# A change to a kernel

A Trainium2 kernel in Tile for eight cores. Each change is traced through the code before it is run; then its result is given, and at the end why.

## The inputs

From the reference program:

~~~python
D_MODEL = 1024
BATCH = 1
SEQ = 512
DEPTH = 1
HEAD_DIM = 64
A_HEADS = 6
A_PATTERNS = ((128, 1), (512, 4), (2048, 16))
A_BLOCK = 128
B_HEADS = 4
B_KEY_DIM = 128
B_VAL_DIM = 64
B_CHUNK = 64
C_HEADS = 6
C_BLOCK = 256
C_TOPK = 3
C_QCHUNK = 32
N_BUCKETS = 32
MAX_DISTANCE = 2048
D_FF = 2816
CONV_WIDTH = 3
PLE_DIM = 256
EPS = 1e-6
NEG_BIG = -1e30
A_WIDTH = A_HEADS * HEAD_DIM
B_QK_WIDTH = B_HEADS * B_KEY_DIM
B_V_WIDTH = B_HEADS * B_VAL_DIM
C_WIDTH = C_HEADS * HEAD_DIM
MIX_WIDTH = A_WIDTH + B_V_WIDTH + C_WIDTH
IN_SPLIT_SIZES = (A_WIDTH, A_WIDTH, A_WIDTH, B_QK_WIDTH, B_QK_WIDTH, B_V_WIDTH, B_V_WIDTH, C_WIDTH, C_WIDTH, C_WIDTH)
IN_WIDTH = sum(IN_SPLIT_SIZES)
kernel_name = 'hybrid_dilated_hgrn2_moba_convffn'
_drawn_inputs = setup_float32
def setup_float32(seed: int = 0) -> dict:
    key = jax.random.key(0)
    ks = jax.random.split(key, 17)
    f32 = jnp.float32
    def nrm(k, shape, scale):
        return jax.random.normal(k, shape, f32) * scale
    def gain(k, shape):
        return 1.0 + 0.02 * jax.random.normal(k, shape, f32)
    return {
        'x': nrm(ks[0], (BATCH, SEQ, D_MODEL), 1.0),
        'p': nrm(ks[1], (DEPTH, BATCH, SEQ, PLE_DIM), 1.0),
        'rel_bias': nrm(ks[2], (A_HEADS + C_HEADS, N_BUCKETS), 0.5),
        'norm_mix': gain(ks[3], (DEPTH, D_MODEL)),
        'w_in': nrm(ks[4], (DEPTH, D_MODEL, IN_WIDTH), D_MODEL ** -0.5),
        'w_out': nrm(ks[5], (DEPTH, MIX_WIDTH, D_MODEL), MIX_WIDTH ** -0.5),
        'lower_bounds': nrm(ks[6], (DEPTH, B_QK_WIDTH), 0.1),
        'hgrn_gnorm': gain(ks[7], (DEPTH, B_VAL_DIM)),
        'norm_ffn': gain(ks[8], (DEPTH, D_MODEL)),
        'w_up': nrm(ks[9], (DEPTH, D_MODEL, 2 * D_FF), D_MODEL ** -0.5),
        'conv_w': nrm(ks[10], (DEPTH, CONV_WIDTH, 2 * D_FF), CONV_WIDTH ** -0.5),
        'conv_b': nrm(ks[11], (DEPTH, 2 * D_FF), 0.01),
        'w_down': nrm(ks[12], (DEPTH, D_FF, D_MODEL), D_FF ** -0.5),
        'norm_ple': gain(ks[13], (DEPTH, D_MODEL)),
        'w_pe': nrm(ks[14], (DEPTH, PLE_DIM, D_MODEL), PLE_DIM ** -0.5),
        'w_pg': nrm(ks[15], (DEPTH, D_MODEL, D_MODEL), D_MODEL ** -0.5),
        'norm_final': gain(ks[16], (D_MODEL,)),
    }
def setup_float32(seed=0):
    import zlib
    import numpy as np
    out = dict(_drawn_inputs(seed))
    spreads = {}
    factors = {'norm_mix': 6.067,
     'hgrn_gnorm': 8.0,
     'norm_ffn': 15.294,
     'conv_b': 29.46,
     'norm_ple': 200.0,
     'norm_final': 23.335,
     'w_pg': 22.928,
     'p': 8.0,
     'w_pe': 8.0}
    for name, (base, spread) in spreads.items():
        noise = np.random.default_rng([zlib.crc32(name.encode()), seed]).standard_normal(out[name].shape)
        drawn = base * np.exp(spread * noise) if base else spread * noise
        out[name] = __import__('jax').numpy.asarray(drawn.astype(out[name].dtype))
    for name, factor in factors.items():
        out[name] = (out[name] * factor).astype(out[name].dtype)
    return out
def setup_inputs():
    return {k: jnp.asarray(v).astype(jnp.bfloat16) for k, v in setup_float32(0).items()}
~~~

## The kernel

This version passes the check below. Parts that the changes do not touch are left out, as marked.

~~~python
import math
import numpy as np
import concourse.bass as bass
from concourse import mybir
from concourse.replica_groups import get_cc_xor_peer_info
dt = mybir.dt
A = mybir.AluOpType
F = mybir.ActivationFunctionType
AX = mybir.AxisListType
BF, FH, F32 = dt.bfloat16, dt.float16, dt.float32
GROUPS = [list(range(8))]
EPS = 1e-6
NEG = -1e30
LEVELS = (64, 32, 16, 8, 4, 2, 1)
NL = len(LEVELS)
def input_shard_spec():
    return {"w_down": (None, ("core_a", "core_b", "hbm"), None)}
def _bf16_bits(a):
    u = np.asarray(a, np.float32).view(np.uint32)
    return ((u + 0x7FFF + ((u >> 16) & 1)) >> 16).astype(np.uint16)
def _bf16_round(a):
    return (_bf16_bits(a).astype(np.uint32) << 16).view(np.float32)
def _bucket(d):
    d = np.maximum(d, 0)
    df = np.maximum(d, 16).astype(np.float32)
    large = 16 + (np.log(df / np.float32(16)) / np.float32(math.log(128)) * np.float32(16)).astype(np.int32)
    return np.where(d < 16, d, np.minimum(large, 31))
# ... lines 28 to 30 left out
    ones = np.ones((128, 128), np.float16)
# ... lines 32 to 46 left out
    u_in = (t[:, None] <= t[None]).astype(np.float16)
    u_gt = (t[:, None] > t[None]).astype(np.float16)
    flip = ident[:, ::-1]
# ... lines 50 to 64 left out
        add = np.zeros(640, np.float32)
        if v == 0:
            add = np.log(np.maximum(cnt[dd], 1)).astype(np.float32)
        add[bad] = 0
        hi = _bf16_round(add)
        mid = _bf16_round(add - hi)
        lo = _bf16_round(add - hi - mid)
# ... lines 72 to 76 left out
def kernel(tc, ins, outs):
# ... lines 78 to 96 left out
    act_h256 = nc.scalar.snap(act_half * 256)
    act_t = [nc.scalar.snap(act_half * 2), nc.scalar.snap((1 - act_half) * 2)]
    with (
# ... lines 100 to 102 left out
        tc.tile_pool(name="dr", bufs=1, space=bass.MemoryType.DRAM) as dr,
    ):
        def ps(dtype=F32, n=512):
            return pp.tile([128, n], dtype, name="ps", tag="ps", bufs=4)
        def pa(dtype=F32, n=512):
            return pp.tile([128, n], dtype, name="pa", tag="pa", bufs=3)
        def po(dtype=F32, n=512):
            return pp.tile([128, n], dtype, name="po", tag="po", bufs=1)
        hx_send = [sb.tile([128, 4, 64], FH, name=f"hx_send{i}") for i in range(2)]
        hx = [sb.tile([128, 8, 4, 64], FH, name=f"hx{i}") for i in range(2)]
        s_send = sb.tile([128, 64], FH, name="s_send")
        s_recv = sb.tile([128, 8, 64], FH, name="s_recv")
        mix_send = sb.tile([128, 2, 8, 32], FH, name="mix_send")
        mix_recv = sb.tile([128, 8, 2, 32], FH, name="mix_recv")
        h2_send = [sb.tile([128, 4, 64], FH, name=f"h2_send{i}") for i in range(2)]
        h2_recv = [sb.tile([128, 8, 4, 64], FH, name=f"h2_recv{i}") for i in range(2)]
        y_send = [sb.tile([128, 8, 2, 2, 32], BF, name=f"y_send{i}") for i in range(4)]
        y_recv = [sb.tile([128, 8, 128], BF, name=f"y_recv{i}") for i in range(4)]
        o_send = sb.tile([64, 2, 512], BF, name="o_send")
        o_recv = sb.tile([128, 8, 512], BF, name="o_recv")
        xo = sb.tile([64, 1024], BF, name="xo")
        nc.sync.dma_start(out=xo[:], in_=x_d.rearrange("(a r) d -> a r d", a=2)[:, bass.ds(nc.sync.snap(pid * 32), 32), :])
        prm = sb.tile([64, 128], BF, name="prm")
        nc.gpsimd.memset(prm[:], 0.0)
        prm1 = sb.tile([9, 128], BF, name="prm1")
        nc.gpsimd.memset(prm1[:], 0.0)
        idb = sb.tile([128, 256], BF, name="idb")
        nc.gpsimd.dma_start(out=idb[:].bitcast(dt.uint16), in_=idb_d[:, :])
        c16 = sb.tile([128, c16_np.shape[1]], FH, name="c16")
        wB = sb.tile([128, 8, 384], BF, name="wB")
        wA = sb.tile([128, 8, 3, 2, 64], BF, name="wA")
        rb = sb.tile([35, 2], BF, name="rb")
        oh = sb.tile([35, 2, 640], BF, name="oh")
        flag = sb.tile([128, 1], F32, name="flag")
        def wcols(off, n):
            return w_in[:, bass.ds(off, n)].rearrange("(k p) c -> p k c", p=128)
        identb, onesb = idb[:, 0:128], idb[:, 128:256]
        ident, ones = c16[:, 0:128], c16[:, 128:256]
        u_in, u_gt = c16[:, 256:384], c16[:, 384:512]
# ... lines 142 to 144 left out
        flip = c16[:, 3136:3264]
        nc.scalar.preload_act_table_set("natural_log_exp_and_others")
        epsc = sb.tile([128, 1], F32, name="epsc")
        nc.vector.memset(epsc[:], EPS)
        nc.vector.memset(rb[:], 1.0)
        zero2 = sb.tile([128, 128], FH, name="zero2")
        nc.vector.memset(zero2[:], 0.0)
        nc.vector.memset(o_recv[:], 0.0)
        with nc.allow_non_contiguous_dma(reason="column slices"):
# ... lines 154 to 160 left out
            nc.sync.dma_start(out=wB[:, :, 320:384], in_=wcols(pair * 64 + 2432, 64))
            nc.gpsimd.dma_start(out=oh[:, 0, :].bitcast(dt.uint16).unsqueeze(1), in_=oh_d[:, bass.ds(nc.gpsimd.snap(gpid // 6), 1), :])
            nc.gpsimd.dma_start(out=oh[:, 1, :].bitcast(dt.uint16).unsqueeze(1), in_=oh_d[:, bass.ds(nc.gpsimd.snap(gpid % 2 + 2), 1), :])
        with (
            tc.collective(
# ... lines 166 to 170 left out
        ):
            def warm(n, wt=None):
                wt = wt or po()
                for _ in range(n):
                    nc.tensor.matmul(wt[:], ident, c16[:, 0:512], start=True, stop=True)
            junk = wk.tile([64, 2, 512], BF, name="junk", bufs=1)
            ssq = wk.tile([64, 4], F32, name="ssq", bufs=1)
            nc.scalar.activation(junk[:, 0], xo[:, 0:512], F.Square, accum_out=ssq[:, 0:1])
            nc.vector.tensor_tensor_reduce(junk[:, 1], xo[:, 512:1024], xo[:, 512:1024], scale=1.0 / 1024, scalar=EPS, op0=A.mult, op1=A.add, accum_out=ssq[:, 1:2])
            nc.scalar.activation(ssq[:, 3:4], ssq[:, 0:1], F.Ln, scale=1.0 / 1024, bias=ssq[:, 1:2])
            nc.scalar.activation(ssq[:, 3:4], ssq[:, 3:4], F.Exp, scale=-0.5)
            gp = ps(BF, 1024)
            nc.tensor.transpose(gp[:, 0:9], prm1[:], identb[0:9, 0:9])
            xs = wk.tile([64, 1024], FH, name="xs", bufs=1)
            tps = []
            for i in range(2):
                sl = slice(i * 512, (i + 1) * 512)
                nc.vector.tensor_scalar(xs[:, sl], xo[:, sl], ssq[:, 3:4], None, op0=A.mult)
                tp = ps(FH, 1024)
                for k in range(4):
                    nc.tensor.transpose(tp[:, k * 64:(k + 1) * 64], xs[:, i * 512 + k * 128:i * 512 + (k + 1) * 128], ident[0:64, 0:64])
                tps.append(tp)
            gmix = sb.tile([128, 9], F32, name="gmix")
            nc.vector.tensor_copy(gmix[:], gp[:, 0:9])
            for i in range(2):
                nc.vector.tensor_tensor(
                    hx_send[i][:], tps[i][:, 0:256].rearrange("p (k c) -> p k c", c=64),
                    gmix[:, 4 * i:4 * i + 4].unsqueeze(2).to_broadcast([128, 4, 64]), A.mult)
                inc = cc.remote_dma_broadcast_einops(hx[i][:], hx_send[i][:], remote_sem=cc.sems[i], repeat="R p k c -> S p R k c")
                cc.wait_inc(cc.sems[i], inc, acquire=[hx[i][:]])
            nc.vector.memset(wB[0:1, 0, 128:129], 0.0)
            line = wk.tile([1, 2, 640], F32, name="line", bufs=1)
            line_d = dr.tile([1, 1280], F32, name="line_d")
            bias = sb.tile([128, 2, 512], F32, name="bias")
            for i in range(2):
                for j in range(2):
                    lp = ps()
                    nc.tensor.matmul(lp[0:1, 0:320], rb[:, i:i + 1], oh[:, i, j * 320:(j + 1) * 320], start=True, stop=True)
                    nc.scalar.activation(line[:, i, j * 320:(j + 1) * 320], lp[0:1, 0:320], F.Copy)
            warm(2)
            zp = ps()
            gq = pa()
            nc.tensor.matmul(zp[:, 0:256], zero2[:], c16[:, 0:256], start=True, stop=False, skip_group_check=True)
            nc.tensor.matmul(gq[:], zero2[:], c16[:, 0:512], start=True, stop=False, skip_group_check=True)
            with nc.allow_non_contiguous_dma(reason="column slices"):
                nc.sync.dma_start(out=wB[:, :, 128:256], in_=wcols(pair * 128 + 1152, 128))
# ... lines 217 to 223 left out
                for i in range(2):
                    base = line_d[0:1, 640 * i:640 * i + 512]
                    src = bass.AP(tensor=base.tensor, offset=base.offset, ap=[[1, 128], [1, 512]])
                    nc.sync.dma_start(out=bias[:, i, :], in_=src)
                for j in (2,):
                    nc.sync.dma_start(out=wA[:, :, j, 1, :], in_=wcols(offH + 384 * j, 64))
                    nc.sync.dma_start(out=wA[:, :, j, 0, :], in_=wcols(offF + 384 * j, 64))
                nc.sync.dma_start(out=c16[:, 1408:], in_=c16_d[:, 1408:])
                nc.sync.dma_start(out=flag[:], in_=flag_d[bass.ds(half, 1), :].rearrange("o p -> p o"))
            wo = sb.tile([128, 4, 2, 1024], BF, name="wo")
            w_out = ins["w_out"][0]
            wo8 = wo[:].rearrange("p h a d -> p (h a) d")
            wu = sb.tile([128, 8, 2, 352], BF, name="wu")
            po_ = sb.tile([64, 256], BF, name="po_")
            wpe = sb.tile([128, 2, 1024], BF, name="wpe")
            wd = sb.tile([128, 3, 1024], BF, name="wd")
            wg = sb.tile([128, 8, 1024], BF, name="wg")
            def hold1():
# ... lines 242 to 248 left out
                for i, name in enumerate(("norm_ffn", "norm_ple", "norm_final")):
                    g_ = ins[name][:] if name == "norm_final" else ins[name][0]
                    nc.sync.dma_start(out=prm[8 + 8 * i:16 + 8 * i, :], in_=g_.rearrange("(k p) -> k p", p=128))
                cw = ins["conv_w"][0].rearrange("j (s c) -> s j c", s=2)
                cb = ins["conv_b"][0].rearrange("(s c) -> s c", s=2)
                off = nc.sync.snap(pid * 352)
                for s in range(2):
                    nc.sync.dma_start(out=prm[32 + 6 * s:38 + 6 * s, :], in_=cw[s][:, bass.ds(off, 256)].rearrange("j (i p) -> j i p", p=128))
                nc.sync.dma_start(out=prm[44:48, :], in_=cb[:, bass.ds(off, 256)].rearrange("s (i p) -> s i p", p=128))
                nc.sync.dma_start(out=prm[48:54, 0:96], in_=cw[:, :, bass.ds(off + 256, 96)])
                nc.sync.dma_start(out=prm[54:56, 0:96], in_=cb[:, bass.ds(off + 256, 96)])
            def load_up(s):
                nc.sync.dma_start(out=wu[:, :, s, :], in_=ins["w_up"][0][:, bass.ds(pid * 352 + 2816 * s, 352)].rearrange("(k p) c -> p k c", p=128))
            def hold2():
                nc.vector.memset(po_[0:1, 0:1], 0.0)
                nc.vector.memset(wu[0:1, 0, 1, 0:1], 0.0)
                for a in range(2):
                    nc.sync.dma_start(out=po_[a * 32:(a + 1) * 32, :], in_=ins["p"][0, 0][bass.ds(pid * 32 + 256 * a, 32), :])
                load_up(1)
                nc.sync.dma_start(out=wpe[:], in_=ins["w_pe"][0].rearrange("(k p) d -> p k d", p=128))
            def hold3():
                nc.vector.memset(wg[0:1, 0, 0:1], 0.0)
                nc.vector.memset(wd[0:1, 0, 0:1], 0.0)
                nc.sync.dma_start(out=wd[:, 0:2, :], in_=ins["w_down"][0][0:256, :].rearrange("(k p) d -> p k d", p=128))
                nc.sync.dma_start(out=wd[0:96, 2, :], in_=ins["w_down"][0][256:352, :])
                for k in range(4):
                    nc.sync.dma_start(out=wg[:, 2 * k:2 * k + 2, :], in_=ins["w_pg"][0][k * 256:(k + 1) * 256, :].rearrange("(k p) d -> p k d", p=128))
            def h_all(k):
                return hx[k // 4][:].rearrange("p r k (a t) -> p k a r t", a=2)[:, k % 4]
            hTo = sb.tile([128, 8, 256], FH, name="hTo")
            hTx = sb.tile([128, 8, 256], FH, name="hTx")
            for i in range(2):
                for eng, dst, off in ((nc.vector, hTo, dve_own), (nc.gpsimd, hTx, pool_other)):
                    eng.tensor_copy(
                        dst[:, 4 * i:4 * i + 4, :].rearrange("p k (r t) -> p k r t", t=32),
                        hx[i][:, :, :, bass.ds(off, 32)].rearrange("p r k t -> p k r t"))
            def h_own(k, u=None):
                return hTo[:, k, :] if u is None else hTo[:, k, u * 128:(u + 1) * 128]
            def h_tile(k, t):
                return (hTo if t < 2 else hTx)[:, k, (t % 2) * 128:(t % 2) * 128 + 128]
            z = wk.tile([128, 256], F32, name="z", tag="f256", bufs=6)
            az = wk.tile([128, 256], F32, name="az", tag="f256", bufs=6)
            def acc(out, lhsT, rhs, k):
                nc.tensor.matmul(out, lhsT, rhs, start=False, stop=k == 7, skip_group_check=True)
            def proj_f(ks):
                for u in range(2):
                    for k in ks:
                        acc(zp[:, u * 128:(u + 1) * 128], h_own(k, u), wB[:, k, 0:128], k)
            def proj_ig(ks):
                for k in ks:
                    acc(gq[:, 256:512], wB[:, k, 256:384], h_own(k), k)
            proj_f(range(4))
            proj_ig(range(2))
# ... lines 302 to 304 left out
            proj_ig(range(2, 8))
            ip = ps()
            for u in range(2):
                for k in range(8):
                    nc.tensor.matmul(ip[:, u * 64:(u + 1) * 64], h_own(k, u), wB[:, k, 256:320], start=k == 0, stop=k == 7)
            for k in range(8):
                acc(gq[:, 0:256], wB[:, k, 128:256], h_own(k), k)
            nc.scalar.activation(az[:], az[:], F.Exp, scale=-1.0)
            nc.scalar.activation(az[:], az[:], F.Ln, bias=1.0)
            lf = wk.tile([128, 256], F32, name="lf", tag="f256", bufs=6)
            nc.vector.scalar_tensor_tensor(lf[:], z[:], 0.0, az[:], op0=A.min, op1=A.subtract)
            kin = sb.tile([128, 256], FH, name="kin")
            lfh = sb.tile([128, 2, 128], FH, name="lfh")
            nc.vector.tensor_scalar(lfh[:].rearrange("p u k -> p (u k)"), lf[:], math.log(1e-30), None, op0=A.max)
            nc.vector.tensor_sub(z[:], lf[:], z[:])
            sg = wk.tile([128, 512], F32, name="sg", tag="f512", bufs=4)
            nc.scalar.activation(sg[:], gq[:], F.Exp, scale=-1.0)
            nc.scalar.activation(kin[:], z[:], F.Exp)
            vB = sb.tile([128, 2, 64], FH, name="vB")
            nc.vector.tensor_copy(vB[:].rearrange("p u e -> p (u e)"), ip[:, 0:128])
            nc.vector.tensor_scalar(sg[:], sg[:], 1e38, None, op0=A.min)
            E = sb.tile([128, 2, NL, 2, 64], FH, name="E")
            def decays(u, l0, l1):
                n = (l1 - l0) * 128
                dp = ps()
                nc.tensor.matmul(dp[:, 0:n], lfh[:, u, :], u_lv[:, l0 * 128:l1 * 128], start=True, stop=True)
                nc.scalar.activation(E[:, u, l0:l1].rearrange("p l s c -> p (l s c)"), dp[:, 0:n], F.Exp)
            qT = sb.tile([128, 512], FH, name="qT")
            kT = sb.tile([128, 512], FH, name="kT")
            vA = sb.tile([128, 4, 128], FH, name="vA")
            def rev(ap_):
                return ap_.rearrange("p (t c) -> p t c", c=128)[:, :, ::-1]
            def nat(ap_):
                return ap_.rearrange("p (t c) -> p t c", c=128)
            mixf = mix_send[:].rearrange("p a s t -> p (a s t)")
            tiles = ((1, 1, 4, 0), (1, 0, 3, 128), (0, 3, 4, 0), (0, 2, 3, 128), (0, 1, 2, 256), (0, 0, 1, 384))
            live = {}
            def scores(i):
                h, t, nk, m0 = tiles[i]
                lo, n = 64 * h, nk * 128
                spp = pa()
                nc.tensor.matmul(spp[:, 0:n], qT[lo:lo + 64, t * 128:(t + 1) * 128], kT[lo:lo + 64, 0:n], start=True, stop=True)
                s = wk.tile([128, 512], F32, name="s", tag="f512", bufs=4)
                mx = wk.tile([128, 3], F32, name="mx", bufs=3)
                nc.vector.tensor_tensor_reduce(s[:, 0:n], spp[:, 0:n], bias[:, h, m0:m0 + n], scale=-1.0, scalar=-NEG, op0=A.add, op1=A.min, accum_out=mx[:, 0:1])
                live[i] = (s, mx)
            def expo(i):
                n = tiles[i][2] * 128
                s, mx = live[i]
                P = wk.tile([128, 512], FH, name="P", bufs=3)
                nc.scalar.activation(P[:, 0:n], s[:, 0:n], F.Exp, bias=mx[:, 0:1], scale=-1.0, accum_out=mx[:, 1:2])
                live[i] = (P, mx)
            def norms(i):
                P, mx = live[i]
                nc.vector.reciprocal(mx[:, 2:3], mx[:, 1:2])
                dg = wk.tile([128, 128], FH, name="dg", bufs=3)
                nc.vector.tensor_scalar(dg[:], flip, mx[:, 2:3], None, op0=A.mult)
                live[i] = (P, dg)
            def probs(i, on_act):
                nk = tiles[i][2]
                P, dg = live[i]
                ptp = pa()
                for b in range(nk):
                    nc.tensor.matmul(ptp[:, b * 128:(b + 1) * 128], P[:, b * 128:(b + 1) * 128], dg[:], start=True, stop=True)
                PT = wk.tile([128, 512], FH, name="PT", bufs=3)
                if on_act:
                    nc.scalar.activation(PT[:, 0:nk * 128], ptp[:, 0:nk * 128], F.Copy)
                else:
                    nc.vector.tensor_copy(PT[:, 0:nk * 128], ptp[:, 0:nk * 128])
                live[i] = PT
            def values(i):
                h, t, nk, m0 = tiles[i]
                lo, PT = 64 * h, live[i]
                for b in range(nk):
                    dst = (ot2 if i >= 4 else otp)[lo:lo + 64, t * 128:(t + 1) * 128]
                    nc.tensor.matmul(dst, vA[:, b, lo:lo + 64], PT[:, b * 128:(b + 1) * 128], start=b == 0, stop=b == nk - 1, skip_group_check=True)
            def finish(lo, c0, c1):
                nc.vector.tensor_copy(mixf[lo:lo + 64, c0:c1], otp[lo:lo + 64, c0:c1])
            pk, pq = pa(), pa()
            def proj_a(dst, j, ks):
                for k in ks:
                    nc.tensor.matmul(dst[:].rearrange("p (a r t) -> p a r t", a=2, r=8), wA[:, k, j].rearrange("p f c -> p (f c)"), h_all(k), start=k == 0, stop=k == 7)
            decays(0, 0, 4)
            decays(1, 0, 4)
            sp = ps()
            nc.tensor.matmul(sp[:, 128:256], u_gt, lfh[:, 1, :], start=True, stop=True)
            nc.tensor.matmul(sp[:, 0:128], u_gt, lfh[:, 0, :], start=True, stop=False)
            nc.tensor.matmul(sp[:, 0:128], ones, lfh[:, 1, :], start=False, stop=True)
            proj_a(pk, 1, range(2))
            kp = ps(FH, 1024)
            for u in range(2):
                nc.tensor.transpose(kp[:, u * 128:(u + 1) * 128], kin[:, u * 128:(u + 1) * 128], ident)
            nc.scalar.activation(sg[:], sg[:], F.Ln, bias=1.0)
            nc.scalar.activation(sg[:], sg[:], F.Exp, scale=-1.0)
            kst = wk.tile([128, 256], FH, name="kst", bufs=1)
            nc.scalar.activation(kst[:], sp[:, 0:256], F.Exp)
            qB = sb.tile([128, 256], FH, name="qB")
            gB = sb.tile([128, 256], F32, name="gB")
            kB = sb.tile([128, 256], FH, name="kB")
            nc.vector.tensor_copy(kB[:], kp[:, 0:256])
            nc.vector.tensor_mul(kst[:], kst[:], kin[:])
            nc.vector.tensor_tensor(qB[:], gq[:, 0:256], sg[:, 0:256], A.mult)
            decays(0, 4, 7)
            decays(1, 4, 7)
            proj_a(pk, 1, range(2, 6))
            bp = ps()
            nc.tensor.matmul(bp[:, 0:128], lfh[:, 1, :], u_in, start=True, stop=True)
            nc.tensor.matmul(bp[:, 128:256], lfh[:, 0, :], u_gt, start=True, stop=True)
            nc.tensor.matmul(bp[:, 256:384], lfh[:, 0, :], u_in, start=True, stop=True)
            nc.tensor.matmul(bp[:, 384:512], lfh[:, 1, :], u_in, start=True, stop=False)
            nc.tensor.matmul(bp[:, 384:512], lfh[:, 0, :], ones, start=False, stop=True)
            EX = wk.tile([128, 512], FH, name="EX", bufs=1)
            nc.scalar.activation(EX[:], bp[:], F.Exp)
            proj_a(pk, 1, range(6, 8))
            nc.scalar.activation(kT[:], pk[:], F.Copy)
            ql = sb.tile([128, 8, 128], FH, name="ql")
            kl = sb.tile([128, 8, 128], FH, name="kl")
            def scaled(l0, l1):
                for l in range(l0, l1):
                    m = LEVELS[l]
                    qv = qB[:].rearrange("p (u g s m) -> p u g s m", u=2, s=2, m=m)
                    kv = kB[:].rearrange("p (u g s m) -> p u g s m", u=2, s=2, m=m)
                    nc.vector.tensor_tensor(
                        ql[:, l].rearrange("p (u g m) -> p u g m", u=2, m=m),
                        E[:, :, l, 0, :].rearrange("p u (g m) -> p u g m", m=m), qv[:, :, :, 1, :], A.mult)
                    (nc.gpsimd if l in (1, 3, 5) else nc.vector).tensor_tensor(
                        kl[:, l].rearrange("p (u g m) -> p u g m", u=2, m=m),
                        E[:, :, l, 1, :].rearrange("p u (g m) -> p u g m", m=m), kv[:, :, :, 0, :], A.mult)
            nc.vector.tensor_tensor(gB[64:128, :], gq[64:128, 256:512], sg[64:128, 256:512], A.mult)
            scaled(0, 4)
            nc.gpsimd.tensor_scalar(gB[64:128, :], gB[64:128, :], gmix[64:128, 8:9], None, op0=A.mult)
            scaled(4, 7)
            stp = ps()
            for u in range(2):
                nc.tensor.matmul(stp[:, 0:64], kst[:, u * 128:(u + 1) * 128], vB[:, u, :], start=u == 0, stop=u == 1)
            nc.vector.tensor_copy(s_send[:], stp[:, 0:64])
            inc = cc.remote_dma_broadcast_einops(s_recv[:], s_send[:], remote_sem=cc.sems[2], repeat="R p f -> S p R f")
            cc.wait_inc(cc.sems[2], inc, acquire=[s_recv[:]])
            nc.vector.tensor_mul(ql[:, 7], EX[:, 0:128], qB[:, 128:256])
            nc.vector.tensor_mul(kl[:, 7], EX[:, 128:256], kB[:, 0:128])
            qst = sb.tile([128, 256], FH, name="qst")
            nc.vector.tensor_mul(qst[:], EX[:, 256:512], qB[:])
            proj_a(pq, 0, range(8))
            nc.scalar.activation(rev(qT[64:128, 0:256]), nat(pq[64:128, bass.ds(act_h256, 256)]), F.Copy, scale=0.125)
            nc.scalar.activation(rev(qT[0:64, :]), nat(pq[0:64, :]), F.Copy, scale=0.125)
            pv = ps()
            def proj_v(t):
                for k in range(8):
                    nc.tensor.matmul(pv[:, t * 128:(t + 1) * 128], h_tile(k, t), wA[:, k, 2].rearrange("p f c -> p (f c)"), start=k == 0, stop=k == 7)
            def v_copy(o):
                nc.scalar.activation(vA[:, bass.ds(act_t[o], 2), :], nat(pv[:, o * 256:(o + 1) * 256]), F.Copy)
            Am = sb.tile([128, 10, 128], FH, name="Am")
            order = [(kl[:, l], ql[:, l]) for l in range(7)]
            order += [(kB[:, u * 128:(u + 1) * 128], qB[:, u * 128:(u + 1) * 128]) for u in range(2)]
            order += [(kl[:, 7], ql[:, 7])]
            def block(b0):
                b1 = min(b0 + 4, 10)
                ap_ = ps()
                for b in range(b0, b1):
                    nc.tensor.matmul(ap_[:, (b - b0) * 128:(b - b0 + 1) * 128], order[b][0], order[b][1], start=True, stop=True)
                n = (b1 - b0) * 128
                nc.vector.tensor_tensor(Am[:, b0:b1].rearrange("p b c -> p (b c)"), ap_[:, 0:n], mask[:, b0 * 128:b1 * 128], A.mult)
            hold1()
            proj_v(0)
            scores(0)
            scores(1)
            proj_v(1)
            expo(0)
            block(0)
            norms(0)
            expo(1)
            scores(2)
            v_copy(0)
            vp = ps()
            for l in range(NL):
                for u in range(2):
                    nc.tensor.matmul(vp[u * 64:(u + 1) * 64, l * 64:(l + 1) * 64], sel[:, l, :], vB[:, u, :], start=True, stop=True, skip_group_check=True)
            vl = sb.tile([128, NL, 64], FH, name="vl")
            nc.scalar.activation(vl[:].rearrange("p l c -> p (l c)"), vp[:, 0:448], F.Copy)
            norms(1)
            block(4)
            proj_v(2)
            probs(0, True)
            expo(2)
            proj_v(3)
            v_copy(1)
            block(8)
            probs(1, False)
            ssel = wk.tile([128, 64], FH, name="ssel", bufs=1)
            nc.vector.tensor_scalar(ssel[:], s_recv[:, bass.ds(dve_pair2, 1), :].rearrange("p o e -> p (o e)"), flag[:], None, op0=A.mult)
            scores(3)
            scores(4)
            norms(2)
            scores(5)
            otp = po()
            values(0)
            zero = zero2[:, 0:64]
            op = ps()
            oo = op[64:128, 0:256]
            nc.tensor.matmul(oo, zero, qB[:], start=True, stop=False, skip_group_check=True)
            for l, m in enumerate(LEVELS):
                ov = oo.rearrange("p (g s m) -> p g s m", s=2, m=m)[:, :, 1, :]
                nc.tensor.matmul(ov, vl[:, l, :], Am[:, l].rearrange("p (g m) -> p g m", m=m), start=False, stop=False, skip_group_check=True)
            for u in range(2):
                nc.tensor.matmul(op[64:128, u * 128:(u + 1) * 128], vB[:, u, :], Am[:, 7 + u], start=False, stop=False, skip_group_check=True)
            nc.tensor.matmul(op[64:128, 128:256], vB[:, 0, :], Am[:, 9], start=False, stop=False, skip_group_check=True)
            nc.tensor.matmul(oo, ssel[:], qst[:], start=False, stop=True, skip_group_check=True)
            osq = wk.tile([128, 256], BF, name="osq", bufs=1)
            expo(3)
            expo(4)
            nc.scalar.activation(osq[64:128, :], oo, F.Square)
            probs(2, True)
            values(1)
            norms(3)
            norms(4)
            nc.vector.tensor_tensor(gB[64:128, :], oo, gB[64:128, :], A.mult)
            probs(3, False)
            np_ = ps()
            nc.tensor.matmul(np_[64:128, 0:256], onesb[64:128, 0:64], osq[64:128, :], start=True, stop=True)
            wt, ot2 = ps(), ps()
            expo(5)
            values(2)
            orr = wk.tile([128, 256], F32, name="orr", tag="f256", bufs=6)
            nc.scalar.activation(orr[64:128, :], np_[64:128, 0:256], F.Ln, scale=1.0 / 64, bias=epsc[64:128, :])
            nc.scalar.activation(orr[64:128, :], orr[64:128, :], F.Exp, scale=-0.5)
            norms(5)
            probs(4, False)
            warm(1, wt)
            probs(5, False)
            values(3)
            finish(64, 0, 256)
            nc.scalar.activation(mixf[0:64, 256:512], otp[0:64, 256:512], F.Copy)
            nc.vector.tensor_tensor(mix_send[64:128, 1].rearrange("p s t -> p (s t)"), gB[64:128, :], orr[64:128, :], A.mult)
            values(4)
            values(5)
            warm(5, wt)
            nc.scalar.activation(mixf[0:64, 0:256], ot2[0:64, 0:256], F.Copy)
            hold2()
            inc = cc.remote_dma_broadcast_einops(mix_recv[:], mix_send[:], remote_sem=cc.sems[3], rearrange="R p a S t -> S p R a t")
            cc.wait_inc(cc.sems[3], inc, acquire=[mix_recv[:]])
            xps = [ps(), ps()]
            for i in range(2):
                nc.tensor.matmul(xps[i][:, 0:256], zero2[:], kT[:, 0:256], start=True, stop=False, skip_group_check=True)
                for d in range(4):
                    nc.tensor.matmul(xps[i][:, d * 64:(d + 1) * 64], xo[:, (4 * i + d) * 128:(4 * i + d + 1) * 128], identb[0:64, 0:64], start=False, stop=False, skip_group_check=True)
            mixT = sb.tile([128, 8, 64], FH, name="mixT")
            nc.vector.tensor_copy(mixT[0:64].rearrange("p r c -> p (r c)"), mix_recv[0:64].rearrange("p r a t -> p (r a t)"))
            for h, copy in enumerate((nc.vector.tensor_copy, nc.gpsimd.tensor_copy, nc.scalar.copy, nc.scalar.copy)):
                copy(
                    mixT[64:128, 2 * h:2 * h + 2, :].rearrange("p a (q t) -> p a q t", q=2),
                    mix_recv[64:128, 2 * h:2 * h + 2, :, :].rearrange("p q a t -> p a q t"))
            gp2 = ps(BF, 1024)
            nc.tensor.transpose(gp2[:, 0:64], prm[0:64, :], identb[0:64, 0:64])
            prc = sb.tile([128, 64], F32, name="prc")
            nc.vector.tensor_copy(prc[:], gp2[:, 0:64])
            warm(1)
            for i in range(2):
                for k in range(8):
                    for d in range(4):
                        c0 = (4 * i + d) * 128
                        nc.tensor.matmul(xps[i][:, d * 64:(d + 1) * 64], wo8[:, k, c0:c0 + 128], mixT[:, k, :], start=False, stop=k == 7, skip_group_check=True)
            x1 = sb.tile([128, 512], F32, name="x1")
            def b8(col):
                return col.unsqueeze(2).to_broadcast([128, 8, 64])
            def v8(t_):
                return t_.rearrange("p (k c) -> p k c", c=64)
            tick = sb.tile([1, 1], F32, name="tick")
            def rstd_of(srcs, act=False):
                sp_ = ps()
                w = 512 // len(srcs)
                n = 0
                for src in srcs:
                    sq = wk.tile([128, w], BF, name="sq", tag="sq")
                    nc.scalar.activation(sq[:], src, F.Square)
                    nc.vector.tensor_copy(tick[:], sq[0:1, 0:1])
                    for k in range(w // 64):
                        nc.tensor.matmul(sp_[:, 0:64], onesb, sq[:, k * 64:(k + 1) * 64], start=n == 0, stop=n == 7)
                        n += 1
                r = wk.tile([128, 64], F32, name="r")
                if act:
                    nc.scalar.activation(r[:], sp_[:, 0:64], F.Ln, scale=1.0 / 1024, bias=epsc[:])
                    nc.scalar.activation(r[:], r[:], F.Exp, scale=-0.5)
                    return r
                v = wk.tile([128, 64], F32, name="v")
                u_ = wk.tile([128, 64], F32, name="u_")
                nc.vector.tensor_scalar(v[:], sp_[:, 0:64], 0.5 / 1024, 0.5 * EPS, op0=A.mult, op1=A.add)
                nc.vector.tensor_scalar(r[:].bitcast(dt.int32), v[:].bitcast(dt.int32), -0.5, float(0x5F3759DF - 0x400000), op0=A.mult, op1=A.add)
                for _ in range(2):
                    nc.vector.tensor_mul(u_[:], r[:], r[:])
                    nc.vector.tensor_mul(u_[:], u_[:], v[:])
                    nc.vector.scalar_tensor_tensor(r[:], u_[:], 1.5, r[:], op0=A.subtract, op1=A.mult)
                return r
            def rb_(r, n):
                return r[:].unsqueeze(1).to_broadcast([128, n, 64])
            def b4(col, n):
                return col.unsqueeze(2).to_broadcast([128, n, 64])
            r1 = rstd_of([t_[:, 0:256] for t_ in xps], True)
            xg = wk.tile([128, 512], F32, name="xg", tag="f512", bufs=4)
            for i in range(2):
                nc.vector.tensor_tensor(v8(xg[:, i * 256:(i + 1) * 256]), v8(xps[i][:, 0:256]), b4(prc[:, 8 + 4 * i:12 + 4 * i], 4), A.mult)
            dmy = sb.tile([1, 1], F32, name="dmy")
            nc.scalar.activation(dmy[:], epsc[0:1, :], F.Silu)
            for i in range(2):
                nc.vector.tensor_tensor(h2_send[i][:], v8(xg[:, i * 256:(i + 1) * 256]), rb_(r1, 4), A.mult)
                inc = cc.remote_dma_broadcast_einops(h2_recv[i][:], h2_send[i][:], remote_sem=cc.sems[4 + i], repeat="R p k c -> S p R k c")
                cc.wait_inc(cc.sems[4 + i], inc, acquire=[h2_recv[i][:]])
            hold3()
            warm(6)
            pop = ps(BF, 1024)
            for k in range(2):
                nc.tensor.transpose(pop[:, k * 64:(k + 1) * 64], po_[:, k * 128:(k + 1) * 128], identb[0:64, 0:64])
            poT = sb.tile([128, 2, 64], BF, name="poT")
            nc.vector.tensor_copy(poT[:].rearrange("p k c -> p (k c)"), pop[:, 0:128])
            plp = pa()
            for d in range(8):
                for k in range(2):
                    nc.tensor.matmul(plp[:, d * 64:(d + 1) * 64], wpe[:, k, d * 128:(d + 1) * 128], poT[:, k, :], start=k == 0, stop=k == 1)
            for i in range(2):
                nc.scalar.activation(x1[:, i * 256:(i + 1) * 256], xps[i][:, 0:256], F.Copy)
            diag = mask[:, 0:1024].rearrange("p (k c) -> p k c", c=128)
            nc.gpsimd.tensor_tensor(diag, ident.unsqueeze(1).to_broadcast([128, 8, 128]), prc[:, 24:32].unsqueeze(2).to_broadcast([128, 8, 128]), A.mult)
            ple = sb.tile([128, 512], FH, name="ple")
            nc.scalar.activation(ple[:], plp[:], F.Copy, scale=0.5)
            h2v = [t_[:].rearrange("p r k (a t) -> p k a r t", a=2) for t_ in h2_recv]
            def col(M, i, s, j):
                if i < 2:
                    c0 = 32 + 6 * s + 2 * j + i if j < 3 else 44 + 2 * s + i
                else:
                    c0 = 48 + 3 * s + j if j < 3 else 54 + s
                return prc[0:M, c0:c0 + 1]
            acts = []
            def ytile(s):
                return wk.tile([128, 512], F32, name=f"y{s}", tag="f512", bufs=4)
            yps = {}
            def down(d, i):
                a_, M = acts[i]
                nc.tensor.matmul(yps[d][:], wd[0:M, i, d * 128:(d + 1) * 128], a_[0:M, :], start=i == 0, stop=i == 2)
            ups, ys = {}, {}
            def up(i):
                ups[i] = [ps(), ps()]
                order = [(s, k) for kk in (0, 4) for s in range(2) for k in range(kk, kk + 4)] if i == 0 else [(s, k) for s in range(2) for k in range(8)]
                for s, k in order:
                    nc.tensor.matmul(ups[i][s][:].rearrange("p (a r t) -> p a r t", a=2, r=8), wu[:, k, s, i * 128:i * 128 + 128], h2v[k // 4][:, k % 4], start=k == 0, stop=k == 7)
                ys[i] = [ytile(0), ytile(1)]
            def tap2(i, s):
                nc.scalar.activation(ys[i][s][:], ups[i][s][:], F.Identity, scale=col(128, i, s, 2), bias=col(128, i, s, 3))
            def taps(i):
                for j, d in ((1, 1), (0, 2)):
                    for s in range(2):
                        nc.vector.scalar_tensor_tensor(ys[i][s][:, d:512], ups[i][s][:, 0:512 - d], col(128, i, s, j), ys[i][s][:, d:512], op0=A.mult, op1=A.add)
            def glu(i):
                nc.scalar.activation(ys[i][0][:], ys[i][0][:], F.Silu)
                a_ = sb.tile([128, 512], BF, name=f"act{i}")
                nc.gpsimd.tensor_mul(a_[:], ys[i][0][:], ys[i][1][:])
                acts.append((a_, 128))
            M = 96
# ... lines 661 to 672 left out
            y0, y1 = ytile(0), wk.tile([128, 512], FH, name="y1h", bufs=1)
            sil = wk.tile([128, 512], FH, name="silh", bufs=1)
            nc.scalar.activation(y0[0:M, :], up0[0:M, :], F.Identity, scale=col(M, 2, 0, 2), bias=col(M, 2, 0, 3))
            glu(1)
            a_ = sb.tile([128, 512], BF, name="act2")
# ... lines 678 to 726 left out
            x2 = sb.tile([128, 512], F32, name="x2")
            h3 = sb.tile([128, 8, 64], BF, name="h3")
            x2p = sb.tile([128, 512], FH, name="x2p")
            sq2 = sb.tile([128, 512], BF, name="sq2")
# ... lines 731 to 734 left out
            def total(i):
                rps[i] = ps()
                for r in range(8):
                    nc.tensor.matmul(rps[i][:, 0:128], identb, y_recv[i][:, r, :], start=r == 0, stop=r == 7)
                sl = slice(i * 128, (i + 1) * 128)
                nc.vector.tensor_tensor(x2[:, sl], rps[i][:, 0:128], x1[:, sl], A.add)
                nc.vector.tensor_tensor(h3[:, 2 * i:2 * i + 2, :], v8(x2[:, sl]), b4(prc[:, 16 + 2 * i:18 + 2 * i], 2), A.mult)
                nc.scalar.activation(sq2[:, sl], x2[:, sl], F.Square)
            def gate(i, ds=range(8)):
                for k in range(2 * i, 2 * i + 2):
                    for d in ds:
                        nc.tensor.matmul(gtp[d // 4][:, (d % 4) * 64:(d % 4 + 1) * 64], wg[:, k, d * 128:(d + 1) * 128], h3[:, k, :], start=False, stop=k == 7, skip_group_check=True)
            n2p = pa()
            def squares(k0, k1):
                for k in range(k0, k1):
                    nc.tensor.matmul(n2p[:, 0:64], onesb, sq2[:, k * 64:(k + 1) * 64], start=k == 0, stop=k == 7)
# ... lines 751 to 757 left out
            r2 = wk.tile([128, 64], F32, name="r")
# ... lines 759 to 762 left out
            for h in range(2):
                for i in range(1, 4):
                    gate(i, range(4 * h, 4 * h + 4))
                g_ = wk.tile([128, 256], F32, name="g_", tag="f256", bufs=6)
                nc.vector.tensor_tensor(v8(g_[:]), v8(gtp[h][:, 0:256]), rb_(r2, 4), A.mult)
                th = wk.tile([128, 256], FH, name="th", bufs=2)
# ... lines 769 to 772 left out
            sq3 = sb.tile([128, 512], BF, name="sq3")
# ... lines 774 to 776 left out
            x3 = sb.tile([128, 512], FH, name="x3")
# ... lines 778 to 785 left out
            def turned(i):
                for k in range(4):
                    c0 = i * 256 + (k % 2) * 128
                    nc.tensor.matmul(tpo[k // 2][0:64, c0:c0 + 128], x3[:, (4 * i + k) * 64:(4 * i + k + 1) * 64], diag[:, 4 * i + k, :], start=True, stop=True)
# ... lines 790 to 793 left out
            r3 = wk.tile([64, 1], F32, name="r3", bufs=1)
# ... lines 795 to 822 left out
~~~

## The check

Each version is built for the chip and then run in the instruction-level simulator with its race detector on. The run must end, and the outputs must be finite and agree with the reference within bounds. A version can fail by a data race, a semaphore race, a deadlock, NaN or inf, wrong values, a read of memory that it has not written, or a refusal by the build. The simulator fills memory that was never written with NaN and refuses most reads of bytes that still belong to an earlier tile. Tile gives a tile its slot at its first write; tiles of one tag take their slots in the order in which the code first writes them, while other ready work may be reordered; a deadlock over slots is found when the kernel is built. The race detector takes semaphore waits and drains, with what follows from them, as order. Queue order serves between TensorE's matmuls and transposes, except in the row-tile case below; on another engine it does not order a compute instruction's write after an earlier compute instruction's read, whatever the distance. It also counts as data races, when nothing orders them, two engines on one PSUM bank and 32-partition quadrant, reads included; two matmuls from different row tiles of one tiling mode into one bank and quadrant; and two Pool instructions in which different Q7 cores both read or both write the same 16 partitions, the cores being counted from each operand's start partition. A wait on an engine's compute instruction covers its earlier compute instructions. Most reads of SBUF or PSUM bytes last written under another tensor's name are refused, padding included.

## Change 1, to the kernel above

~~~diff
--- before.py
+++ after.py
@@ -356,9 +356,8 @@
                 live[i] = (P, mx)
             def norms(i):
                 P, mx = live[i]
-                nc.vector.reciprocal(mx[:, 2:3], mx[:, 1:2])
                 dg = wk.tile([128, 128], FH, name="dg", bufs=3)
-                nc.vector.tensor_scalar(dg[:], flip, mx[:, 2:3], None, op0=A.mult)
+                nc.gpsimd.tensor_tensor(dg[:], flip, mx[:, 1:2].to_broadcast([128, 128]), A.divide)
                 live[i] = (P, dg)
             def probs(i, on_act):
                 nk = tiles[i][2]
~~~

### Trace

1. The diff has one hunk, inside `norms(i)`.
   - Removed: `nc.vector.reciprocal(mx[:, 2:3], mx[:, 1:2])`, the only printed writer of `mx` column 2.
   - Replaced: the Vector `tensor_scalar` into `dg` becomes `nc.gpsimd.tensor_tensor(dg[:], flip, mx[:, 1:2].to_broadcast([128, 128]), A.divide)`.
   - Touched: tags `dg` and `mx` (3 slots each) and the constant `flip`. No PSUM, explicit semaphore, shape or loop bound changes.

2. Operands and memory. `dg` is a [128,128] FH tile from `wk`. `flip` is `c16[:, 3136:3264]`, width 128, FH. `mx[:, 1:2]` is [128,1] F32, broadcast with step 0 to width 128. `wk.tile` is used without a space, and `dg` was a matmul operand before, so all three lie in SBUF. The Trainium skill's PSUM page bars GpSimd from PSUM; no operand here is there. All start at partition 0 and dim 0 steps one row, so the broadcast stays inside each partition. Legal by memory.

3. Is a Pool `tensor_tensor` with FH and F32 inputs and a step-0 input plausible? The printed `nc.gpsimd.tensor_tensor(diag, ident.unsqueeze(1).to_broadcast(...), prc[:, 24:32].unsqueeze(2).to_broadcast(...), A.mult)` has FH and F32 inputs, step-0 operands and an FH output. The form is therefore accepted with mult. Whether divide is accepted on Pool is a separate matter: the Trainium skill does not say, and no printed Pool line uses it. This stays as residual build risk.

4. Who writes the bytes read? `mx[:, 1:2]` is the `accum_out` of `expo(i)`'s Exp on ScalarE. Call order: expo(0), block(0), norms(0); expo(1), scores(2), v_copy(0), then norms(1); expo(2) before norms(2); expo(3), expo(4) before norms(3), norms(4); expo(5) before norms(5). Each accumulator is traced before its divide. The edge ScalarE to Pool replaces ScalarE to Vector, and Tile derives it from the access. `flip` lies in columns loaded by `c16[:, 1408:]`, traced far earlier. No unwritten read.

5. Is column 2 still read? `norms` was the only printed user of `mx[:, 2:3]`; after the edit `live[i] = (P, dg)` drops `mx`. Column 2 is neither written nor read, so its NaN fill stays unseen.

6. Values. Before: flip × (1/sum). After: flip / sum. `scores` stores s as the negated sum of logits and bias, with a min accumulation capped at 1e30; `expo` takes Exp(−s + min). The largest exponent is 0, so the sum is at least about 1 and at most about 512. Flip entries are 0 or 1: 0/sum is 0, 1/sum lies around 0.002 to 1, inside FH's range. The operand order is flip over sum, as needed. The difference is rounding only, below the FH output rounding. No inf, no reversed quotient.

7. Slots of `dg`, 3 buffers. Writes go 0,1,2,3,4,5. dg(3) needs probs(0) to have read slot 0; probs(0) precedes norms(3). dg(4) needs probs(1), earlier; dg(5) needs probs(2), traced before norms(3). Readers are TensorE matmuls, so Tile places a TensorE to Pool wait. No cycle.

8. Slots of `mx`, 3 buffers. scores(3) reuses mx(0), released by norms(0) on Pool; scores(4) waits on norms(1); scores(5) on norms(2), traced just before it. Could Pool be stuck earlier? Its printed compute ahead of norms(0) includes `hTx` copies, odd-level `kl` products and the `gB` scale, all depending on earlier work. Collective issue code is hidden in the library; the printed sends for `s_recv` precede norms(0) and need no `dg`. The mix send follows all norms. No wait loop appears.

9. Race rules. Can different Q7 cores share 16 partitions? The divide starts every operand at partition 0, so core k reads and writes only 16k to 16k+15. The `gB` instruction starts at partition 64 and both reads and writes there: its core 0 would meet partitions 64–79, which core 4 covers in the divide. They touch different tensors: `gB`, `gmix` against `dg`, `flip`, `mx`. Different bytes, so no conflict. The later `diag` write touches `mask`, also disjoint from `flip`; both merely read c16 elsewhere.

10. Vector and Pool sharing SBUF ports only blocks time, per the SBUF page. Space does not grow. The riskiest new access is Pool's read of `mx[:, 1:2]`, closed by the tracked dependency on `expo`'s accumulator. Divide's legality on Pool is the one unsettled point, a possible build refusal; the printed lines otherwise point to a pass.

Verdict before the run: it passes the check (chance of passing: 71 in 100).

### Result

The version was refused by the build.

~~~text
AssertionError: tensor_tensor on nc.gpsimd: divide with in0 dt.float16, in1 dt.float32 and out dt.float16 has no Pool-engine datapath: with a floating-point out the Pool engine runs only pow, or add, subtract and mult on floating-point inputs (neuron-cc: NCC_IBIR766 "the Pool engine only supports pow/add/subtract/mult for float TensorTensor", or NCC_IXCG966 / NCC_IXCG083 when in0 is a 32- or 64-bit integer); use nc.vector.tensor_tensor
~~~

## Trying a fix

Steps 3 and 10 left divide on Pool open; the build settles it. The message refuses `divide` with in0 float16 (`flip`), in1 float32 (`mx[:, 1:2]` broadcast) and out float16 (`dg`): with a floating-point output, Pool has only pow, or add, subtract and mult. Those operands are exactly the added `nc.gpsimd.tensor_tensor(..., A.divide)` in `norms`. The other printed Pool arithmetic uses `A.mult` or `tensor_mul`, so no other printed line has the slip. A repair that keeps the product on Pool can supply 1/sum by a legal operation before Pool multiplies. `nc.vector.reciprocal` into the still allocated `mx` column 2 does so. The message's advice is `nc.vector.tensor_tensor`, but that would take the [128, 128] product off Pool, which is the change's main move.

~~~diff
--- before.py
+++ after.py
@@ -358,5 +358,6 @@
                 P, mx = live[i]
                 dg = wk.tile([128, 128], FH, name="dg", bufs=3)
-                nc.gpsimd.tensor_tensor(dg[:], flip, mx[:, 1:2].to_broadcast([128, 128]), A.divide)
+                nc.vector.reciprocal(mx[:, 2:3], mx[:, 1:2])
+                nc.gpsimd.tensor_tensor(dg[:], flip, mx[:, 2:3].to_broadcast([128, 128]), A.mult)
                 live[i] = (P, dg)
             def probs(i, on_act):
~~~

Mult on Pool with float16, step-0 float32 and float16 output is the form that the `diag` line already uses, so the refusal should go. The reciprocal is the original one, and Tile orders its write before Pool's read. Slots and bytes do not grow; all operands start at partition 0. The remaining risk is an ordering or slot fault that the build error hid, for instance against left-out Pool work; that weighs little. Chance of passing: 88 in 100.

The patched version passed the check.

The run confirms that the build accepts a Pool multiply of `flip` by the step-0 F32 column and that the checker reports nothing else; the patched version was not run on a chip. The patch cures the fault for the check. It gives up the change's removal of the Vector reciprocal but keeps the [128, 128] product on Pool. The float16 output that step 3 and the forecast give to `diag` rests on left-out lines that define `mask`, so it was only likely.

## Why change 1 failed

The build's message states the deciding rule: when the output is floating-point, a Pool `tensor_tensor` on floating-point inputs may only be a power, an addition, a subtraction or a multiplication. The opcode fails, before any question of data, slots or order. Before the change, these lines took the reciprocal and did the scaling on Vector, so Pool had no part in `norms`, and no division was asked of it.

On a chip. The build refuses this version, so no program exists and nothing reaches a chip.

The trace in hindsight. Step 3 asked the right question, whether divide is accepted on Pool, and left it open. Step 10 then called it "the one unsettled point" and still forecast a pass. The mixed input dtypes and the step-0 broadcast were tested against the `diag` line, but the one element that line does not share, the opcode, received no more weight than a residual risk. Every printed Pool `tensor_tensor` is a multiply, and the kernel before the change took its reciprocal on Vector. That showed divide to be untried on Pool, though the refusal rule itself appears only in the message.

Step 2's "Legal by memory" covered memory only, as it says, and step 5 is right that `norms` was the only printed user of `mx[:, 2:3]`. Step 9 is right that the `gB` instruction and the divide touch different bytes. Its claims on `diag`, that `mask` is disjoint from `flip` and that both instructions merely read `c16`, rest on the left-out lines that define `mask`; if `mask` is a slice of `c16`, `diag` also writes there. Its "Different bytes, so no conflict" does not answer the rule in the check, which names two Q7 cores that both read or both write the same 16 partitions and does not mention bytes. Step 9 itself puts core 0 of the `gB` instruction and core 4 of the divide on partitions 64–79, and it shows no wait between them. The patched version keeps that pair of Pool instructions, with a multiply in place of the divide, and nothing was reported. That bears out the step's conclusion for the check, but by the rule in the check the reason is some order between the two, not the bytes.

To carry over. When an elementwise operation moves from Vector to Pool, check the ALU opcode for that engine and output dtype separately from memory, shape and dtype mix: a floating-point Pool tensor_tensor is limited to pow, add, subtract and mult.
